# A change to a kernel

A Trainium2 kernel in raw Bass. Each change is traced through the code before it is run; then its result is given, and at the end why.

## The inputs

From the reference program:

~~~python
D_MODEL = 1024
BATCH = 1
SEQ = 512
DEPTH = 2
DEC_BATCH = 1
DEC_SEQ = 512
PAST_LEN = 128
HEAD_DIM = 128
N_MEM = 256
MEM_HEADS = 4
MEM_WIDTH = MEM_HEADS * HEAD_DIM
DIL_GROUPS = ((128, 1), (512, 4), (2048, 16))
DIL_HEADS = 8
DIL_WIDTH = DIL_HEADS * HEAD_DIM
GLA_HEADS = 4
GLA_DK = D_MODEL // 2 // GLA_HEADS
GLA_DV = D_MODEL // GLA_HEADS
GLA_KW = GLA_HEADS * GLA_DK
GLA_VW = GLA_HEADS * GLA_DV
GLA_RANK = 16
GLA_TAU = 16.0
GLA_CHUNK = 64
BRANCH_A = DIL_WIDTH + MEM_WIDTH
BRANCH_B = GLA_VW + MEM_WIDTH
IN_A = 3 * len(DIL_GROUPS) * DIL_WIDTH + MEM_WIDTH + BRANCH_A
IN_B = 2 * GLA_KW + GLA_VW + 2 * GLA_RANK + MEM_WIDTH + BRANCH_B
N_A = (DEPTH + 1) // 2
N_B = DEPTH // 2
EPS = 1e-6
NEG = -1e30
kernel_name = 'hybrid_dilated_gla_memory_encoder'
F32 = jnp.float32
_drawn_inputs = setup_inputs
def setup_inputs(seed: int = 0) -> dict:
    key = jax.random.key(seed)
    ks = jax.random.split(key, 24)
    def w(k, shape, fan_in):
        return jax.random.normal(k, shape, F32) * (fan_in ** -0.5)
    def gain(k, shape):
        return 1.0 + 0.02 * jax.random.normal(k, shape, F32)
    return {
        'x_prompt': jax.random.normal(ks[0], (BATCH, SEQ, D_MODEL), F32),
        'x_sample': jax.random.normal(ks[1], (DEC_BATCH, DEC_SEQ, D_MODEL), F32),
        'mem_prompt': jax.random.normal(ks[2], (BATCH, N_MEM, D_MODEL), F32),
        'mem_sample': jax.random.normal(ks[3], (DEC_BATCH, N_MEM, D_MODEL), F32),
        'a_ln': gain(ks[4], (N_A, D_MODEL)),
        'a_win': w(ks[5], (N_A, D_MODEL, IN_A), D_MODEL),
        'a_mln': gain(ks[6], (N_A, D_MODEL)),
        'a_wmem': w(ks[7], (N_A, D_MODEL, 2 * MEM_WIDTH), D_MODEL),
        'a_wout': w(ks[8], (N_A, BRANCH_A, D_MODEL), BRANCH_A),
        'b_ln': gain(ks[9], (N_B, D_MODEL)),
        'b_win': w(ks[10], (N_B, D_MODEL, IN_B), D_MODEL),
        'b_wg_f': w(ks[11], (N_B, GLA_RANK, GLA_KW), GLA_RANK),
        'b_bg_f': 0.1 * jax.random.normal(ks[12], (N_B, GLA_KW), F32),
        'b_wg_b': w(ks[13], (N_B, GLA_RANK, GLA_KW), GLA_RANK),
        'b_bg_b': 0.1 * jax.random.normal(ks[14], (N_B, GLA_KW), F32),
        'b_onorm': gain(ks[15], (N_B, GLA_DV)),
        'b_mln': gain(ks[16], (N_B, D_MODEL)),
        'b_wmem': w(ks[17], (N_B, D_MODEL, 2 * MEM_WIDTH), D_MODEL),
        'b_wout': w(ks[18], (N_B, BRANCH_B, D_MODEL), BRANCH_B),
        'lnf': gain(ks[19], (D_MODEL,)),
    }
def setup_inputs(seed=0):
    import zlib
    import numpy as np
    out = dict(_drawn_inputs(seed))
    spreads = {}
    factors = {'a_ln': 8.0,
     'a_mln': 8.0,
     'b_ln': 3.149,
     'b_bg_f': 4.2,
     'b_bg_b': 11.96,
     'b_onorm': 55.752,
     'b_mln': 23.995,
     'lnf': 8.049}
    for name, (base, spread) in spreads.items():
        noise = np.random.default_rng([zlib.crc32(name.encode()), seed]).standard_normal(out[name].shape)
        drawn = base * np.exp(spread * noise) if base else spread * noise
        out[name] = __import__('jax').numpy.asarray(drawn.astype(out[name].dtype))
    for name, factor in factors.items():
        out[name] = (out[name] * factor).astype(out[name].dtype)
    return out
~~~

## The kernel

This version passes the check below. Parts that the changes do not touch are left out, as marked.

~~~python
from contextlib import ExitStack
import numpy as np
import concourse.bass as bass
from concourse import mybir
F32 = mybir.dt.float32
F32R = mybir.dt.float32r
U32 = mybir.dt.uint32
ALU = mybir.AluOpType
ACT = mybir.ActivationFunctionType
AX = mybir.AxisListType.X
P = 128
D = 1024
KC = D // P
SEQ = 512
NS = 2
TOK = NS * SEQ
NT = TOK // P
HD = 128
NMEM = 256
MT = NS * NMEM
DIL_HEADS = 8
DIL_W = DIL_HEADS * HD
NG = 3
MEM_HEADS = 4
MEM_W = MEM_HEADS * HD
RES = 4
# ... lines 27 to 29 left out
FC = BRANCH // P
GLA_HEADS = 4
GDV = 256
# ... lines 33 to 55 left out
def need(engine, semaphore, count):
    if not isinstance(count, int) or count > 0:
        engine.wait_ge(semaphore, count)
# ... lines 59 to 64 left out
    act.activation(out, out, ACT.Exp, scale=-0.5).then_inc(root, 1)
# ... lines 66 to 74 left out
def build(nc, A):
    with ExitStack() as top:
        def sb(name, shape, dt=F32, stack=top):
            return stack.enter_context(nc.sbuf_tensor(name, shape, dt))
# ... lines 79 to 88 left out
        z_ps = [ps("z_ps0", 512), ps("z_ps1", 512)]
        s_ps = ps("s_ps", 1024)
        t_ps = ps("t_ps", 1024)
# ... lines 92 to 94 left out
        ones = sb("ones", [P, P])
        gains = sb("gains", [P, 5, KC])
# ... lines 97 to 106 left out
        h_done, hh_done, hl_pool, hl_dve, diag_done, row_done = (
            sem("norm_" + n) for n in ("h_done", "hh_done", "hl_pool", "hl_dve", "diag_done", "row_done"))
        acc_whole = sem("acc_whole")
        x_stored, mt_stored = sem("x_stored"), sem("mt_stored")
        dil_stored = sem("dil_y_stored")
        wv_in = [sem("wv_in0"), sem("wv_in1")]
        k_scratch = scratch("k_scratch", (P, MEM_HEADS, MT))
# ... lines 114 to 119 left out
        def w_view(w, col):
            return w.rearrange("(k p) c -> p k c", p=P)[:, :, bass.ds(col, P)]
        def w_load(sp, w, col, slot, j, nk=KC):
# ... lines 123 to 133 left out
        def unit(pe, j, slot, s, hi, lo, width=SEQ, nk=KC, arrival=None):
# ... lines 135 to 140 left out
            for k in range(nk):
                if arrival is not None:
                    pe.wait_ge(arrival, k + 1)
                pe.matmul(z_ps[s][:, 0:width], w_hi[slot][:, k, :], hi[k][:, tok], start=(k == 0), stop=False)
                pe.matmul(z_ps[s][:, 0:width], w_hi[slot][:, k, :], lo[k][:, tok], start=False, stop=False)
                mm = pe.matmul(z_ps[s][:, 0:width], w_lo[slot][:, k, :], hi[k][:, tok], start=False,
                               stop=(k == nk - 1))
            mm.then_inc(z_ready[s], 1)
        def silu_pair(act, j, outs):
            for s in range(NS):
                act.wait_ge(z_ready[s], j + 1)
                act.activation(outs[s], z_ps[s][:], ACT.Silu).then_inc(z_free[s], 1)
# ... lines 153 to 192 left out
        def op_split_hi(act, j, i, u):
            if i in (0, 5, 6):
                act.wait_ge(raw_in[{0: 2, 5: 3, 6: 4}[i]], 16 * j + 16)
            else:
                act.wait_ge(s_sum, 4 * j + {1: 1, 2: 2, 3: 4, 4: 3}[i])
            need(act, prod, OPS * j + i + 1 - RING)
            act.activation(op_ring(w_hi, u), op_raw[i], ACT.Copy).then_inc(hi_op, 1)
        def op_split_lo(eng, j, i, u):
            eng.wait_ge(hi_op, OPS * j + i + 1)
            eng.tensor_tensor(op_ring(w_lo, u), op_raw[i], op_ring(w_hi, u).bitcast(F32), ALU.subtract).then_inc(lo_op, 1)
        def product(pe, h_hi, h_lo, j, p, i, u, arrival=None):
            out = {0: CHAIN[p], 1: CROSS, 2: CHAIN[p], 3: CROSS, 4: CHAIN[p], 5: SINGLE[p], 6: CHAIN[p]}[i]
            if i == 0 and p in (0, 4):
                need(pe, z_dve, 3 * j)
            if i == 0 and 0 < p < 4:
                need(pe, z_act, 4 * j - 4)
            if i == 1:
                need(pe, z_dve, 3 * j - 2)
            if i in (2, 3, 4):
                pe.wait_ge(z_act, 4 * j + i - 1)
            if i == 5 and p == 0:
                need(pe, z_act, 4 * j)
            if i == 5 and 0 < p < 4:
                need(pe, z_dve, 3 * j)
            if i == 5 and p == 4:
                need(pe, z_act, 4 * j - 4)
            if i == 6:
                pe.wait_ge(z_dve, 3 * j + 2)
            pe.wait_ge(lo_op, OPS * j + i + 1)
            a_hi, a_lo = op_ring(w_hi, u), op_ring(w_lo, u)
            for k in range(4):
                if arrival is not None:
                    arrival(i, k)
                first = k == 0 and i in (0, 1, 5)
                pe.matmul(out, a_hi[:, k, :], h_hi[:, i, k, :], start=first, stop=False, skip_group_check=True)
                pe.matmul(out, a_hi[:, k, :], h_lo[:, i, k, :], start=False, stop=False, skip_group_check=True)
                mm = pe.matmul(out, a_lo[:, k, :], h_hi[:, i, k, :], start=False, stop=(k == 3), skip_group_check=True)
            mm.then_inc(prod, 1)
# ... lines 231 to 233 left out
        def norm_split(tag, xT, acc, gain, hi, lo, first_chunk, st):
            NB, N = 4, NS * KC
            rstd, var, tmp = (sb(f"{tag}_{n}", [P, NT], stack=st) for n in ("rstd", "var", "tmp"))
            diag = sb(f"{tag}_diag", [P, NT, P], stack=st)
# ... lines 238 to 240 left out
            banks = (o_ps, v_ps)
# ... lines 242 to 249 left out
            def low_part(eng, n):
                k, s = n // NS, n % NS
                eng.wait_ge(hh_done, n + 1)
# ... lines 253 to 257 left out
            def _(act):
                root_start(act, rstd[:], var[:], var_done, root, M0)
                split_hi(act, first_chunk, first_chunk // 2, first_chunk % 2)
                for n in range(N):
                    k, s = n // NS, n % NS
                    act.wait_ge(h_done, n + 1)
                    act.activation(hi[:, k, toks[s]], h[n % NB][:], ACT.Copy).then_inc(hh_done, 1)
# ... lines 265 to 267 left out
            def _(pe):
                for t in range(NT):
                    pe.wait_ge(acc_whole, t // 4 + 1)
                    mm = pe.matmul(z_ps[1][:, t:t + 1], acc[0][:, t * P:(t + 1) * P], ones[:, 0:1], start=True,
                                   stop=True)
                mm.then_inc(sum_done, 1)
                for t in range(NT):
                    pe.wait_ge(diag_done, t + 1)
                    pe.matmul(banks[t // 4][:, t % 4 * P:(t % 4 + 1) * P], ones[:], diag[:, t, :], start=True, stop=True)\
                        .then_inc(row_done, 1)
# ... lines 278 to 281 left out
                for n in range(N):
                    k, s = n // NS, n % NS
                    low_part_done(pe, n)
                    pe.matmul(z_ps[s][:], w_hi[slot][:, k, :], hi[:, k, toks[s]], start=(k == 0), stop=False)
                    pe.matmul(z_ps[s][:], w_hi[slot][:, k, :], lo[:, k, toks[s]], start=False, stop=False)
                    mm = pe.matmul(z_ps[s][:], w_lo[slot][:, k, :], hi[:, k, toks[s]], start=False, stop=(k == KC - 1))
                    if k == KC - 1:
                        mm.then_inc(z_ready[s], 1)
            @block.vector
            def _(dve):
# ... lines 292 to 295 left out
                dve.tensor_scalar(var[:], z_ps[1][:, 0:NT], 1.0 / D, EPS, ALU.mult, ALU.add).then_inc(var_done, 1)
                root_refine(dve, rstd[:], var[:], tmp[:], root, step, M0)
                dve.wait_ge(step, 4 * (M0 + 1))
                for t in range(NT):
                    dve.tensor_scalar(diag[:, t, :], ident[:], rstd[:, t:t + 1], None, ALU.mult).then_inc(diag_done, 1)
                split_lo(dve, first_chunk, first_chunk % 2)
                for n in range(N + 2):
                    if n < N:
# ... lines 304 to 306 left out
                        if n < NS:
                            dve.wait_ge(row_done, (s + 1) * NT // NS)
                        out, x, r = h[n % NB][:], xT[:, k, toks[s]], banks[s][:]
                        dve.scalar_tensor_tensor(out=out, in0=x, scalar=gains[:, gain, k:k + 1], in1=r,
                                                 op0=ALU.mult, op1=ALU.mult).then_inc(h_done, 1)
                    if n >= 2 and on_dve(n - 2):
                        low_part(dve, n - 2).then_inc(hl_dve, 1)
                split_lo(dve, first_chunk + 1, (first_chunk + 1) % 2)
            @block.gpsimd
            def _(pool):
                for n in range(N):
                    if not on_dve(n):
                        low_part(pool, n).then_inc(hl_pool, 1)
# ... lines 320 to 330 stand in the diff
            names = [f"row_in{i}" for i in range(NR)] + [f"wk_in{i}" for i in range(MEM_HEADS)] + [
                "turned", "moved0", "moved1", "sq_done", "diag_done", "row_done", "m_row_done", "hs_done", "sums_done", "hh_done",
                "hl_done", "gains_turned", "gains_moved", "mg_done", "kv_done", "kv_moved", "kv_out0", "kv_out1"]
            pro_sems = [nc.alloc_semaphore("pro_" + n) for n in names]
            row_in, wk_in = pro_sems[:NR], pro_sems[NR:NR + MEM_HEADS]
# ... lines 336 to 351 stand in the diff
                eng.wait_ge(hs_done, at + ks)
            def operand_ready(eng, o, b):
                if o in SUMS:
                    eng.wait_ge(sums_done, 2 * SUMS.index(o) + b + 1)
                else:
                    d, s = {0: (0, 0), 3: (1, 1), 5: (1, 0)}[o]
                    scaled_done(eng, d, s, 2 * b + 2)
            @block.sync
            def _(sp):
                def row(t):
                    need(sp, turned, t + 1 - NR)
# ... lines 363 to 382 stand in the diff
                pool.memset(half_col[:], 0.5)
                pool.memset(cell[0][:], 0.0).then_inc(aux_in, 1)
                op_split_lo(pool, 0, 0, 0)
                for n in range(1, 5):
                    weight_sum(pool, 0, n)
                for i in range(1, RING):
                    op_split_lo(pool, 0, i, i)
                for n in range(1, 5):
                    weight_sum(pool, 1, n)
            @block.tensor
            def _(pe):
                def turn(t):
                    pe.wait_ge(row_in[t % NR], 16 * (t // NR) + 16)
                    for b in range(2):
                        need(pe, moved[b], t - 1)
                    dst = (s_ps, t_ps)[t % 2]
                    for k in range(KC):
                        tr = pe.transpose(dst[:, k * P:(k + 1) * P], rows[t % NR][:, k * P:(k + 1) * P], ident[:])
# ... lines 401 to 466 stand in the diff
                    for b in range(2):
# ... lines 468 to 474 stand in the diff
                    if n >= 2:
                        act.wait_ge(kv_out[n % 2], 16 * (n // 2))
                    act.activation(out_row[n % 2], src, ACT.Copy).then_inc(kv_moved, 1)
                    act.wait_ge(kv_moved, n + 1)
# ... lines 479 to 524 stand in the diff
                def row(t):
                    evac(dve, lambda o, i: dve.tensor_copy(o, i), t, 1)
                def variance(g):
                    dve.wait_ge(sq_done, 4 * g + 4)
                    dve.tensor_scalar(var[:, GROUPS[g]], sums[:, GROUPS[g]], 1.0 / D, EPS, ALU.mult, ALU.add).then_inc(var_done, 1)
                def refine(g):
                    c = GROUPS[g]
# ... lines 532 to 538 stand in the diff
                def scale(d, s):
# ... lines 540 to 546 stand in the diff
                        o, i = (a[:, k, :].rearrange("p (r i) -> p r i", r=RES) for a in (o, x))
                        r = banks[s][:].rearrange("p (i r) -> p r i", r=RES)
                        dve.scalar_tensor_tensor(out=o, in0=i, scalar=gains[:, 0, 4 * d + k:4 * d + k + 1], in1=r,
                                                 op0=ALU.mult, op1=ALU.mult).then_inc(hs_done, 1)
                def sums_of(o):
                    for b in range(2):
                        h = slice(2 * b, 2 * b + 2)
                        if o == 1:
                            scaled_done(dve, 0, 1, 2 * b + 2)
                            args = place[1][:, h, :], x12[:, h, :], b11[:, h, :]
# ... lines 557 to 624 stand in the diff
        def outs(qkv, p, c, s, bank, natural):
            tile = qkv[:, PLACE[p][c], s * SEQ:(s + 1) * SEQ]
            if not natural or (p, c) not in ((0, 0), (0, 1), (3, 0)):
                return [(tile, bank)]
            o, b = tile.rearrange("p (i r) -> p i r", r=RES), bank.rearrange("p (r i) -> p i r", r=RES)
            if (p, c) == (0, 0):
                return [(o, b)]
            by = P // 2 // RES
            return [(o[:, 0:by, :], b[:, P - by:P, :]), (o[:, by:P, :], b[:, 0:P - by, :])]
        def evict_act(act, qkv, j, p, i, natural, func=ACT.Copy):
            c, s, bank = {0: (0, 0, CHAIN[p]), 1: (1, 1, CROSS), 2: (0, 1, CHAIN[p]), 6: (1, 0, CHAIN[p])}[i]
            act.wait_ge(prod, OPS * j + i + 1)
            for o, b in outs(qkv, p, c, s, bank, natural):
                part = act.activation(o, b, func)
            part.then_inc(z_act, 1)
        def evict_dve(dve, qkv, j, p, i, natural):
            c, s, bank = {3: (0, 1, CROSS), 4: (1, 1, CHAIN[p]), 5: (0, 0, SINGLE[p])}[i]
            dve.wait_ge(prod, OPS * j + i + 1)
            dve.wait_ge(z_act, 4 * j + {3: 3, 4: 2, 5: 1}[i])
            for o, b in outs(qkv, p, c, s, bank, natural):
                part = dve.tensor_tensor(o, o, b, ALU.add)
            part.then_inc(z_dve, 1)
        def dilated(qkv, work, h_hi, h_lo, y_stored, ended):
            with ExitStack() as st:
                q0, k0 = qkv[:, 0, :], qkv[:, 1, :]
                x = [work[:, s * 8 * 2 * P:(s + 1) * 8 * 2 * P].rearrange("p (t k) -> p t k", t=8) for s in range(NS)]
                v = work[:, 4096:4096 + NG * NT * HD].rearrange("p (g t e) -> p g t e", g=NG, t=NT)
                bias = work[:, 7168:8192].rearrange("p (n k) -> p n k", n=4)
                gate = qkv[:, 2, :]
                mx = sb("mx", [P, 2, 2], stack=st)
                nat = [sb(f"nat{s}", [P, RES, 2], stack=st) for s in range(NS)]
                both = [sb(f"both{s}", [P, 2, RES, 2], stack=st) for s in range(NS)]
                top_, inv = (sb(n, [P, RES], stack=st) for n in ("top", "inv"))
                down, part = (sb(n, [P, 2, RES], stack=st) for n in ("down", "part"))
# ... lines 659 to 669 left out
                TPS = SEQ // P
# ... lines 671 to 677 left out
                def cols(h, p):
                    if h is None:
                        return (QKV_A + p * HD, GATE_A + DIL_W + p * HD)
                    first = [(0, DIL_W), (3 * DIL_W, 4 * DIL_W), (6 * DIL_W, 7 * DIL_W), (2 * DIL_W, 5 * DIL_W),
# ... lines 682 to 684 left out
                def _(sp):
# ... lines 686 to 694 left out
                    sp.dma_start(bias, A["c_bias"]).then_inc(bias_in, 16)
# ... lines 696 to 706 left out
                    for c in range(2):
                        sp.dma_start(w_raw[c][:, 0:KC, :], w_view(A["a_wmem"][0], MEM_W + c * HD)).then_inc(wv_in[c], 16)
                @block.gpsimd
                def _(pool):
# ... lines 711 to 718 left out
                    def factors_out(h, s):
                        pool.wait_ge(fac_done, ordinal(h, s) + 1)
                        pool.dma_start(fac_mem[s].rearrange("(i r) -> i r", r=RES), fac[s][:, 0, :]).then_inc(fac_out, 16)
# ... lines 722 to 724 left out
                    def next_slopes(h):
                        pool.wait_ge(max_done, NT * h + NT)
                        pool.tensor_tensor(bias.rearrange("p r k -> p (r k)"), bias.rearrange("p r k -> p (r k)"),
                                           half_col[:].to_broadcast([P, 8 * P]), ALU.mult).then_inc(bias_ready, 1)
# ... lines 729 to 756 left out
                def _(pe):
# ... lines 758 to 776 left out
                    def turn_probs(h, n):
                        which, half = n // 2, n % 2
# ... lines 779 to 797 left out
                    def weighted_values(h, s):
# ... lines 799 to 808 left out
                        for r in range(TPS):
                            for g in (1, 2):
                                mm = pe.matmul(o_ps[:, r * P:(r + 1) * P], v[:, g, s * TPS + r, :],
# ... lines 812 to 837 left out
                def _(act):
                    def exps(h, n):
                        s, t = 1 - n // TPS, n % TPS
                        act.wait_ge(neg_done, NT * h + n + 1)
                        act.activation(x[s][:, t, :], x[s][:, t, :], ACT.Exp, bias=nat[s][:, t, 0:1],
                                       accum_out=nat[s][:, t, 1:2])
                        act.activation(x[s][:, TPS + t, :], x[s][:, TPS + t, :], ACT.Exp, bias=both[s][:, 1, t, 0:1],
                                       accum_out=both[s][:, 1, t, 1:2]).then_inc(exp_done, 1)
# ... lines 846 to 848 left out
                    def move_probs(h, n):
                        which, half = n // 2, n % 2
# ... lines 851 to 1219 left out
        def memory_b(hi, lo, mix_stored, mix_count, y_stored, spare):
            i, tag = 1, "b"
            with ExitStack() as st:
# ... lines 1223 to 1244 left out
                Q, K, V, G = range(MEM_C)
# ... lines 1246 to 1340 left out
                def _(act):
# ... lines 1342 to 1359 left out
                    def move(h, n):
# ... lines 1361 to 1372 left out
                        if c == Q:
                            out, src = q[:, s * SEQ:(s + 1) * SEQ], z_ps[s][:]
                        else:
                            out, src = (kT if c == K else vT)[:, s * NMEM:(s + 1) * NMEM], z_ps[s][:, 0:NMEM]
# ... lines 1377 to 1414 left out
                def _(dve):
# ... lines 1416 to 1457 left out
                    def memory_rows(b):
                        for k in range(b * KC // 2, (b + 1) * KC // 2):
                            if k % 2 == 0:
                                dve.wait_ge(mh_in[k // 2], 16 if k else 32)
                            need(dve, ml_done, k - 1)
                            dve.scalar_tensor_tensor(out=m_g[k % 2][:], in0=m_hat[:, k, :], scalar=gains[:, 2 * i + 1, k:k + 1],
                                                     in1=m_row[:], op0=ALU.mult, op1=ALU.mult)\
                                .then_inc(mg_done, 1)
                            dve.wait_ge(mh_done, k + 1)
                            dve.tensor_tensor(m_lo[:, k, :], m_g[k % 2][:], m_hi[:, k, :].bitcast(F32), ALU.subtract)\
                                .then_inc(ml_done, 1)
                    def head(h, before, last):
                        for n in range(2 * MEM_C):
# ... lines 1471 to 1478 left out
                            if n == 7:
                                dve.wait_ge(vtr_done, h + 1)
                                need(dve, pv_done, NS * h)
                                dve.tensor_copy(v[:], v_ps[:].rearrange("p (t e) -> p t e", e=HD)).then_inc(v_ready, 1)
# ... lines 1483 to 1499 left out
        def output_projection(i, xT, acc, acc_last, y_a, y_b, st):
# ... lines 1501 to 1509 left out
            sq_done, acc_done = sem(f"{tag}out_sq_done"), sem(f"{tag}out_acc_done")
# ... lines 1511 to 1537 left out
            def _(pool):
# ... lines 1539 to 1543 left out
                def add(c, b):
                    pool.wait_ge(sq_done, c + 1)
# ... lines 1546 to 1565 left out
            def _(pe):
# ... lines 1567 to 1569 left out
                def step(b, f):
                    pe.wait_ge(lo_done, C0 + b + 1)
                    pe.wait_ge(yl, f + 1)
                    for s in range(NS):
# ... lines 1574 to 1576 left out
                        mm = pe.matmul(out, w_lo[(C0 + b) % 2][:, f, :], y_hi[f][:, tok], start=False, stop=(f == FC - 1))
                        if f == FC - 1:
                            mm.then_inc(z_ready[s], 1)
# ... lines 1580 to 1590 left out
            def _(act):
                act.preload_act_table_set("natural_log_exp_and_others")
                for f in range(FC):
# ... lines 1594 to 1596 left out
                    act.activation(y_hi[f], y_raw[f % NB][:], ACT.Copy).then_inc(yh, 1)
                def square(c, b):
# ... lines 1599 to 1605 left out
                    act.activation(out[:], xT[:, c, :] if isinstance(c, int) else xT[:, bass.ds(c, 1), :].rearrange(
                        "p o t -> p (o t)"), ACT.Square).then_inc(sq_done, 1)
# ... lines 1608 to 1619 left out
            def _(dve):
# ... lines 1621 to 1625 left out
                def pair(d2, end, first=False):
                    for n in range(4):
                        if first and n == 2:
                            split_lo(dve, C0 + 2, C0 % 2, nk=FC)
                        b, s = n // 2, n % 2
                        if s == 0 and not first and not (end and b == 1):
# ... lines 1632 to 1636 left out
                        z = first_banks[b][s] if first else z_ps[s][:]
                        if last_stage:
                            dve.tensor_tensor(out, z, res[:, b, s * SEQ:(s + 1) * SEQ], ALU.add).then_inc(z_free[s], 1)
                        else:
                            out, z = out.rearrange("p (i r) -> p i r", r=RES), z.rearrange("p (r i) -> p i r", r=RES)
                            dve.tensor_tensor(out, out, z, ALU.add).then_inc(z_free[s], 1)
                pair(0, False, first=True)
                with dve.Fori(1, PAIRS - 1) as d2:
                    pair(d2, False)
                pair(PAIRS - 1, True)
        mem_stored = [dil_stored, sem("mem_stored1")]
        gla = make_gla(nc, A, locals())
        with ExitStack() as layer:
            qkv = sb("qkv", [P, 8, TOK], stack=layer)
# ... lines 1651 to 1666 stand in the diff
            h_parts = sb("b_parts", [P, 2 * KC, TOK], F32R, stack=layer)
            hi, lo = h_parts[:, 0:KC, :], h_parts[:, KC:2 * KC, :]
            with ExitStack() as inner:
                sb("xb_home", [P, KC, TOK], stack=inner)
                acc = [sb(f"xb_acc{b}", [P, TOK], stack=inner) for b in range(2)]
                with ExitStack() as st:
                    y_b = sb("ay_b", [P, 2 * FC - 2 * KC, TOK], F32R, stack=st)
                    output_projection(0, xb, *acc, h_parts, y_b, st)
# ... lines 1675 to 1680 left out
        with ExitStack() as layer:
# ... lines 1682 to 1687 left out
            final_norm(nc, A, xb, acc, sb, sem, ident, ones, s_ps, t_ps, o_ps, z_ps, acc_whole, sum_done,
                       var_done, root, step)
def final_norm(nc, A, xT, acc, sb, sem, ident, ones, s_ps, t_ps, o_ps, z_ps, acc_whole, sum_done, var_done, root,
               step):
    with ExitStack() as st:
# ... lines 1693 to 1695 left out
        rows = [sb(f"f_rows{i}", [P, D], stack=st) for i in range(3)]
        g_in, g_done, g_moved, turned, moved = (sem("f_" + n) for n in ("g_in", "g_done", "g_moved", "turned", "moved"))
# ... lines 1698 to 1702 left out
        def _(act):
            root_start(act, rstd[:], var[:], var_done, root, M0)
            for b in range(2):
                act.wait_ge(g_done, b + 1)
                act.activation(gain[:, b * 512:(b + 1) * 512], z_ps[b][:], ACT.Copy).then_inc(g_moved, 1)
        @block.tensor
        def _(pe):
            for t in range(NT):
                pe.wait_ge(acc_whole, NS + t // 4 + 1)
                mm = pe.matmul(o_ps[:, t:t + 1], acc[0][:, t * P:(t + 1) * P], ones[:, 0:1], start=True, stop=True)
            mm.then_inc(sum_done, 1)
# ... lines 1714 to 1723 left out
        def _(dve):
# ... lines 1725 to 1728 left out
            dve.tensor_scalar(var[:], o_ps[:, 0:NT], 1.0 / D, EPS, ALU.mult, ALU.add).then_inc(var_done, 1)
# ... lines 1730 to 1732 left out
            for t in range(NT):
                dve.wait_ge(turned, t + 1)
                need(dve, stored[t % 3], 16 * (t // 3))
                dve.scalar_tensor_tensor(out=rows[t % 3][:], in0=turn_ps[t % 2][:], scalar=rstd[:, t:t + 1],
                                         in1=gain[:], op0=ALU.mult, op1=ALU.mult).then_inc(moved, 1)
        @block.sync
        def _(sp):
            sp.dma_start(grow[:], A["lnf"].rearrange("(o d) -> o d", o=1)).then_inc(g_in, 16)
            for t in range(NT):
                out = A["y_prompt" if t < SEQ // P else "y_sample"][0]
                i = t % (SEQ // P)
                sp.wait_ge(moved, t + 1)
                sp.dma_start(out[i * P:(i + 1) * P, :], rows[t % 3][:]).then_inc(stored[t % 3], 16)
            for b in range(3):
                sp.wait_ge(stored[b], 16 * len(range(b, NT, 3)))
def make_gla(nc, A, env):
    sb, sem, unit, w_load = env["sb"], env["sem"], env["unit"], env["w_load"]
    split_hi, split_lo, silu_pair = env["split_hi"], env["split_lo"], env["silu_pair"]
    z_ps, s_ps, t_ps, o_ps, v_ps = env["z_ps"], env["s_ps"], env["t_ps"], env["o_ps"], env["v_ps"]
    z_ready, z_free, ident, ones = env["z_ready"], env["z_free"], env["ident"], env["ones"]
# ... lines 1753 to 1757 left out
    TPS = SEQ // P
    QS = float(GDK) ** -0.5
    Q, K, V, G = 0, 1, 2, 4
    SLOTS = 2 * GLA_C
    FW, BW = 0, 1
    ST = TPS - 1
    def stage(hi, lo, gate, y_stored):
        with ExitStack() as st:
# ... lines 1766 to 1777 left out
            S = buf("S", [P, 2, NS, ST, GDV])
# ... lines 1779 to 1810 left out
            def _(sp):
                sp.dma_start(masks[:], A["c_masks"]).then_inc(c_in, 16)
                sp.dma_start(starts[:], A["c_starts"][:, 0:SEQ]).then_inc(c_in, 16)
# ... lines 1814 to 1830 left out
            def _(pool):
                pool.memset(wg[:], 0.0).then_inc(wg_zero, 1)
                for d, n in enumerate(("b_bg_f", "b_bg_b")):
                    pool.dma_start(bg[:, d, :], A[n][0].rearrange("(h p) -> p h", p=P)).then_inc(bg_in, 16)
# ... lines 1835 to 1839 left out
                def operands(h, n):
# ... lines 1841 to 1845 left out
                    pool.tensor_tensor(E[n % 2][:, 0, :], E[n % 2][:, 0, :], a[:], ALU.mult).then_inc(op_done, 1)
                def squares(h, s):
# ... lines 1848 to 1879 left out
            def _(pe):
                def gates(h):
                    pe.wait_ge(wg_in, 32 * h + 32)
                    need(pe, kd_ready, 2 * h)
                    for d, dst in enumerate((s_ps, t_ps)):
                        for s in range(NS):
                            mm = pe.matmul(dst[:, toks(s)], wg[:, d, :], lrT[:, toks(s)], start=True, stop=True)
                        mm.then_inc(x_done, 1)
                def level(h, i):
# ... lines 1889 to 1902 left out
                    for t in range(NT):
                        tok = slice(t * P, (t + 1) * P)
                        mm = pe.matmul(dst[:, tok], a[:, tok], c[:, tok], start=True, stop=True)
# ... lines 1906 to 1924 left out
                def states(h, r):
# ... lines 1926 to 1932 left out
                    for d in range(2):
                        t = s * TPS + (i if d == FW else TPS - 1 - i)
                        mm = pe.matmul(dst[:, d * GDV:(d + 1) * GDV], kd[:, d, t, :], v[:, t, :], start=True, stop=True)
                    mm.then_inc(st_mm, 1)
                def outputs(h, s):
                    for f, dst in enumerate((o_ps, v_ps)):
# ... lines 1939 to 1944 left out
                        for i in range(TPS):
# ... lines 1946 to 1948 left out
                            mm = pe.matmul(dt, v[:, t, cols], att[:, t, :], start=(i == 0), stop=False,
                                           skip_group_check=True)
                            if i > 0:
                                mm = pe.matmul(dt, S[:, FW, s, i - 1, cols], qi[:, 0, tok], start=False,
# ... lines 1953 to 2311 left out
~~~

## The check

Each version is built for the chip and then run in the instruction-level simulator with its race detector on. The run must end, and the outputs must be finite and agree with the reference within bounds. A version can fail by a data race, a semaphore race, a deadlock, NaN or inf, wrong values, a read of memory that it has not written, or a refusal by the build. The simulator fills memory that was never written with NaN and refuses most reads of bytes that still belong to an earlier tile.

## Change 1, to the kernel above

~~~diff
--- before.py
+++ after.py
@@ -320,11 +320,12 @@
         def prologue(xa, qkv, h_hi, h_lo, early, st):
             NR, NM = 4, MT // P
             N = NT + NM
-            rows, wk = [a[:] for a in early[:NR]], [a[:] for a in early[NR:]]
+            rows, mg, wk = [a[:] for a in early[:NR]], early[NR:NR + 2], [a[:] for a in early[NR + 2:]]
             mt = qkv[:, 4:8, :].rearrange("p a (b i) -> p (a b) i", b=2)
             sums, rstd, var, tmp = (sb(f"an_{n}", [P, N], stack=st) for n in ("sums", "rstd", "var", "tmp"))
             diag = sb("an_diag", [P, NT, P], stack=st)
             out_row = [y[:, b * SEQ:(b + 1) * SEQ] for b in range(2)]
+            squares = qkv[:, 0, :]
             gain_rows = [(A[n] if n == "lnf" else A[n][0]).rearrange("(k p) -> k p", p=P)
                          for n in ("a_ln", "a_mln", "b_ln", "b_mln", "lnf", "b_onorm")]
             NGR = 5 * KC + 2
@@ -336,16 +337,14 @@
             (turned, moved0, moved1, sq_done, diag_done, row_done, m_row_done, hs_done, sums_done, hh_done, hl_done,
              gains_turned, gains_moved, mg_done, kv_done, kv_moved, kv_out0, kv_out1) = pro_sems[NR + MEM_HEADS:]
             moved, kv_out = (moved0, moved1), (kv_out0, kv_out1)
-            srcs = [(A[n][0], i) for n in ("x_prompt", "x_sample") for i in range(SEQ // P)]
-            srcs += [(A[n][0], i) for n in ("mem_prompt", "mem_sample") for i in range(NMEM // P)]
+            srcs = [(A[n][0], i) for n in ("mem_prompt", "mem_sample") for i in range(NMEM // P)]
+            srcs += [(A[n][0], i) for n in ("x_prompt", "x_sample") for i in range(SEQ // P)]
             GROUPS = [slice(0, 4), slice(4, 8), slice(8, 12)]
             banks = (o_ps, v_ps)
             x11, x12, x21, x22 = (xa[:, 4 * d:4 * d + 4, s * SEQ:(s + 1) * SEQ] for d in range(2) for s in range(NS))
             b11 = qkv[:, 2:4, :].rearrange("p a (b i) -> p (a b) i", b=2)
             place = [b11, x11, b11, x22, x12, x21, x21]
             SUMS = [1, 2, 4, 6]
-            HIGH = [0, 5, 1, 2, 3, 4, 6]
-            LOW = [0, 5, 1, 2, 3, 4, 6]
             block = st.enter_context(nc.Block())
             def scaled_done(eng, d, s, ks):
                 at = {(0, 0): 0, (1, 0): 4, (0, 1): 8, (1, 1): 12}[d, s]
@@ -363,20 +362,26 @@
                     need(sp, sq_done, t + 1 - NR)
                     a, i = srcs[t]
                     sp.dma_start(rows[t % NR], a[i * P:(i + 1) * P, :]).then_inc(row_in[t % NR], 16)
+                def key_weights(h):
+                    sp.dma_start(wk[h], w_view(A["a_wmem"][0], h * HD)).then_inc(wk_in[h], 16)
                 sp.dma_start(ident[:], A["c_ident"]).then_inc(ident_in, 16)
-                for t in range(NT):
+                for t in range(NM):
                     row(t)
+                key_weights(0)
+                for t in range(NM, N):
+                    row(t)
+                    if t == NM + 3:
+                        key_weights(1)
                 pair_load(sp, A["a_win"][0], (0, DIL_W), 0)
-                for t in range(NT, N):
-                    row(t)
-                for h in range(MEM_HEADS):
-                    sp.dma_start(wk[h], w_view(A["a_wmem"][0], h * HD)).then_inc(wk_in[h], 16)
+                key_weights(2)
+                key_weights(3)
                 for b in range(2):
-                    sp.wait_ge(moved[b], N)
+                    sp.wait_ge(moved[b], NM)
                 sp.dma_start(mt_scratch, mt).then_inc(mt_stored, 16)
                 pair_load(sp, A["a_win"][0], (3 * DIL_W, 4 * DIL_W), 1)
                 for b in range(2):
                     sp.wait_ge(kv_out[b], 16 * (3 - b))
+                sp.wait_ge(mt_stored, 16)
             @block.gpsimd
             def _(pool):
                 pool.memset(ones[:], 1.0).then_inc(aux_in, 1)
@@ -401,66 +406,78 @@
                     tr.then_inc(turned, 1)
                 def spread(s):
                     for t in range(4):
-                        pe.wait_ge(diag_done, 4 * s + t + 1)
-                        pe.matmul(banks[s][:, t * P:(t + 1) * P], ones[:], diag[:, 4 * s + t, :], start=True, stop=True)\
+                        pe.wait_ge(diag_done, NM + 4 * s + t + 1)
+                        pe.matmul(banks[s][:, t * P:(t + 1) * P], ones[:], diag[:, 4 * (1 - s) + t, :], start=True, stop=True)\
                             .then_inc(row_done, 1)
                 def one(i):
-                    product(pe, h_hi, h_lo, 0, 0, i, i,
-                            arrival=lambda o, k: pe.wait_ge(hl_done, 2 * LOW.index(o) + k // 2 + 1))
-                def keys(h):
-                    pe.wait_ge(wk_in[h], 16)
-                    need(pe, kv_moved, h)
-                    out = (s_ps, t_ps)[h % 2]
-                    for k in range(KC):
+                    product(pe, h_hi, h_lo, 0, 0, i, i, arrival=lambda o, k: pe.wait_ge(hl_done, 2 * o + k // 2 + 1))
+                def keys(h, half):
+                    if half == 0:
+                        pe.wait_ge(wk_in[h], 16)
+                    if half == 0 and h == 0:
+                        pe.wait_ge(gains_moved, 2)
+                    if half == 0 and h == 1:
+                        pe.wait_ge(mg_done, KC)
+                        pe.wait_ge(kv_moved, 1)
+                    if half == 0 and h > 1:
+                        pe.wait_ge(kv_moved, h)
+                    for k in range(4 * half, 4 * half + 4):
                         if h == 0:
                             pe.wait_ge(mg_done, k + 1)
-                        mm = pe.matmul(out[:, 0:MT], wk[h][:, k, :], mt[:, k, :], start=(k == 0), stop=(k == KC - 1))
-                    mm.then_inc(kv_done, 1)
+                        mm = pe.matmul(z_ps[h % 2][:], wk[h][:, k, :], mg[k // 4][:, k % 4, :], start=(k == 0),
+                                       stop=(k == KC - 1))
+                    if half == 1:
+                        mm.then_inc(kv_done, 1)
                 pe.wait_ge(ident_in, 16)
                 pe.wait_ge(aux_in, 1)
-                for t in range(4):
+                for t in range(NM):
                     turn(t)
                 pe.wait_ge(const_in, 16 * 6)
                 pe.transpose(z_ps[0][:, 0:NGR], diag[0:NGR, NT - 1, :], ident[0:NGR, 0:NGR]).then_inc(gains_turned, 1)
-                for t in range(4, 6):
-                    turn(t)
-                spread(0)
+                for m in range(NM):
+                    pe.wait_ge(diag_done, m + 1)
+                    pe.matmul(z_ps[1][:, m * P:(m + 1) * P], ones[:], diag[:, m, :], start=True, stop=True).then_inc(m_row_done, 1)
+                turn(4)
+                turn(5)
+                keys(0, 0)
                 turn(6)
                 turn(7)
+                keys(0, 1)
+                turn(8)
+                spread(0)
+                turn(9)
+                keys(1, 0)
+                turn(10)
+                turn(11)
+                keys(1, 1)
+                keys(2, 0)
                 spread(1)
-                for t in range(NT, N):
-                    turn(t)
-                pe.wait_ge(gains_moved, 2)
+                keys(2, 1)
+                keys(3, 0)
+                keys(3, 1)
+                pe.wait_ge(kv_moved, MEM_HEADS)
                 one(0)
-                for m in range(NM):
-                    pe.wait_ge(diag_done, NT + m + 1)
-                    pe.matmul(z_ps[1][:, m * P:(m + 1) * P], ones[:], diag[:, m, :], start=True, stop=True).then_inc(m_row_done, 1)
                 for b in range(2):
                     pe.wait_ge(moved[b], N)
                 for i in range(1, OPS):
                     one(i)
-                    if i <= MEM_HEADS:
-                        keys(i - 1)
             def evac(eng, copy, t, half):
                 eng.wait_ge(turned, t + 1)
                 src, ks = (s_ps, t_ps)[t % 2][:, half * 512:(half + 1) * 512], slice(4 * half, 4 * half + 4)
-                if t >= NT:
-                    out, src = mt[:, ks, (t - NT) * P:(t - NT + 1) * P], src.rearrange("p (k i) -> p k i", k=4)
+                if t < NM:
+                    out, src = mt[:, ks, t * P:(t + 1) * P], src.rearrange("p (k i) -> p k i", k=4)
                 else:
-                    s, i0 = t // 4, t % 4 * (P // RES)
+                    s, i0 = (t - NM) // 4, (t - NM) % 4 * (P // RES)
                     out = xa[:, ks, s * SEQ:(s + 1) * SEQ].rearrange("p k (r i) -> p k r i", r=RES)[:, :, :, i0:i0 + P // RES]
                     src = src.rearrange("p (k i r) -> p k r i", k=4, r=RES)
                 copy(out, src).then_inc(moved[half], 1)
             @block.scalar
             def _(act):
-                def row(t, both=False):
+                def row(t):
                     act.wait_ge(row_in[t % NR], 16 * (t // NR) + 16)
                     need(act, sq_done, t)
-                    act.activation(y[:], rows[t % NR], ACT.Square, accum_out=sums[:, t:t + 1]).then_inc(sq_done, 1)
+                    act.activation(squares, rows[t % NR], ACT.Square, accum_out=sums[:, t:t + 1]).then_inc(sq_done, 1)
                     evac(act, lambda o, i: act.activation(o, i, ACT.Copy), t, 0)
-                    if both:
-                        act.wait_ge(moved[1], t)
-                        evac(act, lambda o, i: act.activation(o, i, ACT.Copy), t, 1)
                 def start(g):
                     root_start(act, rstd[:, GROUPS[g]], var[:, GROUPS[g]], var_done, root, g)
                 def high(o):
@@ -468,7 +485,7 @@
                         operand_ready(act, o, b)
                         if o == 4:
                             act.wait_ge(turned, N)
-                        if o == 6:
+                        if o in (5, 6):
                             act.wait_ge(kv_done, MEM_HEADS)
                         act.activation(h_hi[:, o, 2 * b:2 * b + 2, :], place[o][:, 2 * b:2 * b + 2, :], ACT.Copy).then_inc(hh_done, 1)
                 def out(n, src, dst):
@@ -479,46 +496,47 @@
                     act.dma_start(dst, out_row[n % 2]).then_inc(kv_out[n % 2], 16)
                 def keys_out(h):
                     act.wait_ge(kv_done, h + 1)
-                    out(h + 1, (s_ps, t_ps)[h % 2][:, 0:MT], k_scratch[:, h, :])
+                    out(h + 1, z_ps[h % 2][:], k_scratch[:, h, :])
                 for i, g in enumerate(gain_rows):
                     act.dma_start(diag[i * KC:i * KC + g.shape[0], NT - 1, :], g).then_inc(const_in, 16)
                 act.preload_act_table_set("natural_log_exp_and_others")
-                for t in range(5):
+                for t in range(NM):
                     row(t)
                 start(0)
-                for t in range(5, NT):
-                    row(t)
-                start(1)
-                high(0)
-                row(NT, True)
-                op_split_hi(act, 0, 0, 0)
-                row(NT + 1, True)
-                high(5)
-                row(NT + 2, True)
-                op_split_hi(act, 0, 1, 1)
-                row(NT + 3, True)
-                start(2)
-                high(1)
-                op_split_hi(act, 0, 2, 2)
-                evict_act(act, qkv, 0, 0, 0, True)
-                op_split_hi(act, 0, 3, 3)
+                row(4)
+                row(5)
                 act.wait_ge(m_row_done, NM)
                 out(0, z_ps[1][:], m_row_scratch)
+                row(6)
+                row(7)
+                start(1)
+                row(8)
+                row(9)
+                keys_out(0)
+                row(10)
+                row(11)
+                start(2)
+                high(0)
+                op_split_hi(act, 0, 0, 0)
+                high(1)
+                op_split_hi(act, 0, 1, 1)
+                keys_out(1)
+                op_split_hi(act, 0, 2, 2)
                 high(2)
+                op_split_hi(act, 0, 3, 3)
+                high(3)
                 op_split_hi(act, 0, 4, 4)
+                high(4)
+                keys_out(2)
+                keys_out(3)
+                high(5)
+                evict_act(act, qkv, 0, 0, 0, True)
+                op_split_hi(act, 0, 5, 5)
+                high(6)
                 evict_act(act, qkv, 0, 0, 1, True)
-                high(3)
-                keys_out(0)
-                op_split_hi(act, 0, 5, 5)
+                op_split_hi(act, 0, 6, 6)
                 evict_act(act, qkv, 0, 0, 2, True)
-                high(4)
-                keys_out(1)
-                op_split_hi(act, 0, 6, 6)
-                keys_out(2)
-                op_split_hi(act, 1, 0, 7)
-                keys_out(3)
-                high(6)
-                for i in range(1, 4):
+                for i in range(4):
                     op_split_hi(act, 1, i, 7 + i)
             @block.vector
             def _(dve):
@@ -532,7 +550,7 @@
                     root_refine(dve, rstd[:, c], var[:, c], tmp[:, c], root, step, g)
                     dve.wait_ge(step, 4 * g + 4)
                     if g == 2:
-                        dve.wait_ge(row_done, 4)
+                        dve.wait_ge(m_row_done, NM)
                     for t in range(4):
                         dve.tensor_scalar(diag[:, 4 * (g % 2) + t, :], ident[:], rstd[:, 4 * g + t:4 * g + t + 1], None, ALU.mult)\
                             .then_inc(diag_done, 1)
@@ -540,7 +558,7 @@
                     dve.wait_ge(row_done, 4 * s + 4)
                     if d == 0:
                         for b in range(2):
-                            dve.wait_ge(moved[b], 4 * s + 4)
+                            dve.wait_ge(moved[b], NM + 4 * s + 4)
                     x = (x11, x12, x21, x22)[2 * d + s]
                     for k in range(4):
                         o = b11 if (d, s) == (0, 0) else x
@@ -557,68 +575,76 @@
                         if o == 2:
                             scaled_done(dve, 1, 1, 2 * b + 2)
                             dve.wait_ge(sums_done, b + 1)
-                            dve.wait_ge(hl_done, 2 * LOW.index(0) + b + 1)
+                            dve.wait_ge(hl_done, b + 1)
                             args = place[2][:, h, :], x22[:, h, :], place[1][:, h, :]
                         if o == 4:
                             dve.wait_ge(hs_done, 12 + 2 * b + 2)
                             args = place[4][:, h, :], x22[:, h, :], x12[:, h, :]
                         if o == 6:
                             dve.wait_ge(sums_done, 2 + b + 1)
-                            dve.wait_ge(hl_done, 2 * LOW.index(5) + b + 1)
+                            dve.wait_ge(hl_done, 2 * 5 + b + 1)
                             args = place[6][:, h, :], x21[:, h, :], place[2][:, h, :]
                         dve.tensor_tensor(*args, ALU.subtract).then_inc(sums_done, 1)
-                def lows(o, parts=(0, 1)):
-                    for b in parts:
-                        dve.wait_ge(hh_done, 2 * HIGH.index(o) + b + 1)
+                def lows(o):
+                    for b in range(2):
+                        dve.wait_ge(hh_done, 2 * o + b + 1)
                         h = slice(2 * b, 2 * b + 2)
                         dve.tensor_tensor(h_lo[:, o, h, :], place[o][:, h, :], h_hi[:, o, h, :].bitcast(F32), ALU.subtract)\
                             .then_inc(hl_done, 1)
-                def memory_rows():
-                    dve.wait_ge(kv_moved, 1)
-                    dve.wait_ge(mt_stored, 16)
-                    for k in range(KC):
-                        dve.scalar_tensor_tensor(out=mt[:, k, :], in0=mt[:, k, :], scalar=gains[:, 1, k:k + 1], in1=z_ps[1][:],
-                                                 op0=ALU.mult, op1=ALU.mult).then_inc(mg_done, 1)
+                def memory_rows(ks):
+                    dve.wait_ge(m_row_done, NM)
+                    for b in range(2):
+                        dve.wait_ge(moved[b], NM)
+                    for k in ks:
+                        dve.scalar_tensor_tensor(out=mg[k // 4][:, k % 4, :], in0=mt[:, k, :], scalar=gains[:, 1, k:k + 1],
+                                                 in1=z_ps[1][:], op0=ALU.mult, op1=ALU.mult).then_inc(mg_done, 1)
                 dve.memset(eps_col[:], EPS).then_inc(eps_set, 1)
-                for t in range(4):
+                for t in range(NM):
                     row(t)
-                variance(0)
-                row(4)
-                refine(0)
-                row(5)
-                row(6)
                 dve.wait_ge(gains_turned, 1)
                 dve.tensor_copy(gains[:].rearrange("p a k -> p (a k)"), z_ps[0][:, 0:5 * KC]).then_inc(gains_moved, 1)
                 dve.tensor_copy(onorm[:], z_ps[0][:, 5 * KC:NGR]).then_inc(gains_moved, 1)
                 dve.wait_ge(gains_moved, 2)
-                scale(0, 0)
+                variance(0)
+                refine(0)
+                row(4)
+                row(5)
+                memory_rows(range(0, 4))
+                row(6)
+                memory_rows(range(4, KC))
                 row(7)
                 variance(1)
+                row(8)
+                refine(1)
+                row(9)
+                scale(0, 0)
+                row(10)
+                row(11)
+                variance(2)
                 scale(1, 0)
-                refine(1)
+                refine(2)
                 lows(0)
                 scale(0, 1)
                 sums_of(1)
-                lows(5)
-                variance(2)
+                lows(1)
                 scale(1, 1)
-                refine(2)
-                lows(1)
                 sums_of(2)
                 lows(2)
-                memory_rows()
                 lows(3)
                 sums_of(4)
                 lows(4)
+                lows(5)
                 sums_of(6)
-                evict_dve(dve, qkv, 0, 0, 3, True)
+                lows(6)
                 dve.wait_ge(lo_op, RING)
                 op_split_lo(dve, 0, 5, 5)
+                evict_dve(dve, qkv, 0, 0, 3, True)
+                op_split_lo(dve, 0, 6, 6)
                 evict_dve(dve, qkv, 0, 0, 4, True)
-                op_split_lo(dve, 0, 6, 6)
-                lows(6)
+                for i in range(2):
+                    op_split_lo(dve, 1, i, 7 + i)
                 evict_dve(dve, qkv, 0, 0, 5, True)
-                for i in range(4):
+                for i in range(2, 4):
                     op_split_lo(dve, 1, i, 7 + i)
             return pro_sems
         PLACE = [(0, 1), (2, 3), (4, 5), (6, 7), (6, 2)]
@@ -1651,16 +1677,16 @@
             y_stored = dil_stored
             work = sb("work", [P, KC * TOK], stack=layer)
             with ExitStack() as st:
-                rows, wk = [], []
+                rows, mg, wk = [], [], []
                 with ExitStack() as first:
                     for t in range(2):
                         sb(f"ah_four{t}", [P, 4, 4, SEQ], stack=first)
                         rows += [sb(f"rows{2 * t + b}", [P, D], stack=first) for b in range(2)]
-                        sb(f"ah_sixth{t}", [P, 4, SEQ], stack=first)
+                        mg.append(sb(f"mg{t}", [P, 4, SEQ], stack=first))
                         wk += [sb(f"wk{2 * t + b}", [P, KC, P], stack=first) for b in range(2)]
                 h_hi, h_lo = (sb(n, [P, OPS, 4, SEQ], F32R, stack=st) for n in ("ah_hi", "ah_lo"))
                 with ExitStack() as inner:
-                    pro_sems = prologue(work[:].rearrange("p (k t) -> p k t", k=KC), qkv, h_hi, h_lo, rows + wk, inner)
+                    pro_sems = prologue(work[:].rearrange("p (k t) -> p k t", k=KC), qkv, h_hi, h_lo, rows + mg + wk, inner)
                 dil_sems = dilated(qkv, work, h_hi, h_lo, y_stored, pro_sems)
             xb = memory_a(qkv, work, y_stored, 16 * DIL_HEADS, y_stored, dil_sems + strassen_sems)
         with ExitStack() as layer:
~~~

### Trace

1. Hunks in order.
- 320: `early` now yields `mg` (two tiles); `squares = qkv[:, 0, :]`.
- 336: `srcs` puts memory rows first (t 0..3), x rows at t 4..11; `HIGH`, `LOW` are removed.
- 363, sync: new load order, `key_weights`, `mt` store after `moved[b] >= 4`, final `mt_stored` wait.
- 401, tensor: `spread` offsets, `keys` in halves into `z_ps[h % 2]` reading `mg`, new order.
- `evac` indices; Square output goes to `squares`.
- 468: `kv_done` wait also for o == 5.
- 479: `keys_out` reads `z_ps`; new scalar order.
- 532, 540, 557: vector waits renumbered; `memory_rows` writes `mg`; new vector order.
- 1651: `ah_sixth{t}` becomes `mg{t}`.

2. Aliasing. The `first` tiles are freed before `h_hi`, `h_lo` (7 × 8 KiB each). Per t: 32 KiB `ah_four`, rows 2 × 4, `mg` 8, `wk` 2 × 4, total 56 KiB. The waits `turned >= N` at o == 4 and `kv_done` at o == 6 match this layout: operand 4 lies on rows, 5 on `mg`, 6 on `wk`. So `h_hi[:, 4..6]` covers rows0/1, mg0, wk0/1, and `h_lo[:, 4..6]` covers rows2/3, mg1, wk2/3.
- `high(5)` overwrites mg0: it waits `kv_done >= 4`, raised by `keys(3, 1)`, which follows the last reader `keys(3, 0)`. `lows(5)` overwrites mg1 after `hh_done >= 11`, which follows that wait.
- `high(4)` overwrites rows0/1: `turned >= 12` covers the transposes. The Squares of t = 8, 9 are covered by `need(act, sq_done, t)` at t = 11 (count 11). `lows(4)` overwrites rows2/3: vector passed `variance(2)`, `sq_done >= 12`.
- `mg` is written under its own name by `memory_rows` for k 0..7 before `keys` reads: h = 0 waits `mg_done >= k + 1`.

3. `diag` and groups. g = 0 (memory) writes slots 0..3, `diag_done` 1..4; g = 1 (prompt) slots 4..7, counts 5..8; g = 2 (sample) slots 0..3, counts 9..12. The memory matmuls wait m + 1 and read slot m. `spread(0)` waits 5..8 and reads 4..7; `spread(1)` waits 9..12 and reads 0..3. Reuse of slots 0..3 waits `m_row_done >= 4`. Slot 7 holds the gain rows until the transpose; vector waits `gains_turned` before any `refine`. Indices agree.

4. `moved`. With `both` gone, scalar alone raises `moved0` and vector alone `moved1`, 12 each. `scale(0, s)` waits 8 and 12, the last x rows being t = 7 and t = 11. `scale(1, s)` follows on the same engine, after those waits. `turn(t)` waits `t - 1`, the evacuation of t − 2 from the same bank.

5. `z_ps[0]`. Gains transpose, then two vector copies (`gains_moved` 2), then `keys(0, 0)`, which waits 2. Between its halves only `turn(6)`, `turn(7)` run, into `s_ps`, `t_ps`; the open group's bank is untouched. `keys_out(0)` waits `kv_done >= 1` and makes `kv_moved` 2; `keys(2, 0)` waits `kv_moved >= 2`. `keys(3, 0)` waits 3, from `keys_out(1)`. Ordered.

6. `z_ps[1]` writers. `keys(1, 0)` waits `mg_done >= 8` and `kv_moved >= 1`, so both readers have finished.

7. `z_ps[1]` readers: are scalar and vector kept apart? Scalar runs `act.wait_ge(m_row_done, NM)` then `out(0, z_ps[1][:], m_row_scratch)`, after its `row(5)`. Vector runs `memory_rows(range(0, 4))` after its `row(5)`, with `in1=z_ps[1][:]`. Its waits are now `m_row_done >= 4` and `moved[b] >= 4`. The removed block held `dve.wait_ge(kv_moved, 1)`, which put these reads after the scalar copy.
- Is vector after scalar by another path? Vector's `row(5)` waits `turned >= 6`; `turn(5)` needs `moved >= 4`, scalar's `row(3)`. Vector's `row(6)` needs `turn(6)`, `moved0 >= 5`, scalar's `row(4)`. Both are earlier than `out(0)`.
- Is scalar after vector? `out(0)` follows waits on `turned >= 6`, `var_done`, `m_row_done`; none implies `mg_done`.
- Both engines are released by the same event, `turn(5)`, then each does one evacuation and reads the whole of `z_ps[1]`, all 128 partitions. The Trainium skill, "PSUM — Partial Sum Buffer", states that two engines on one bank and quadrant at once raise a collision, ScalarE read against VectorE read included. This pair is unordered on every schedule.

8. `mt` store. It waits `moved[b] >= 4`; `memory_rows` now only reads `mt`. Later writes to `qkv[:, 4:8]` are outside the printed prologue: its evictions use p = 0, `PLACE[0] = (0, 1)`. The sync queue ends with the `mt_stored` wait. Block-end handling is left out.

9. `squares` in `qkv[:, 0, :]`, 1024 wide like a row. Successive Squares are ordered by `need(act, sq_done, t)`. `evict_act(..., 0, True)` writes the same place later, after `start(2)` on `var_done`, which follows `sq_done >= 12`. `b11` is `qkv[:, 2:4]`, disjoint. Moving off `y` frees `out_row`.

10. Last key read against products. `kv_moved` counts: `out(0)` 1, `keys_out(0..3)` 2..5. `pe.wait_ge(kv_moved, MEM_HEADS)` is 4, so `z_ps[0]` is free, but `keys_out(3)` may still read `z_ps[1]`. `CHAIN`, `CROSS`, `SINGLE` are left out. In the old code `one(0)` followed `gains_moved >= 2` and ran beside `z_ps[1]` writes, which fits `z_ps[0]`. Product 5 waits `hl_done >= 11`, after `high(5)`, which follows `keys_out(3)` and its `kv_moved >= 5` wait. Products 1..4 cannot be placed from the printed lines.

11. Counts of `hh_done`, `hl_done`. Both engines now run o = 0..6 in order, so 2o + b + 1 holds. `sums_of(2)` waits `b + 1` (lows 0); `sums_of(6)` waits 11 + b (lows 5). `high(3)` waits `hs_done` 14, 16, from `scale(1, 1)`.

12. Deadlock? Memory matmuls need `refine(0)`, which needs `gains_turned` (earlier on tensor) and `start(0)` (after scalar row 3). `keys(0, 1)` needs `mg_done` 8 after vector `row(6)`; `turn(6)` precedes. `spread(0)` needs `refine(1)` after vector `row(8)`; `turn(8)` precedes. `keys_out(0)` precedes scalar `row(10)`, and `keys(0, 1)` is long past. Sync issues `key_weights(0)` before row 4 and `key_weights(1)` after row 7, waiting on nothing later. `op_split_hi(act, 0, 0, 0)` needs `pair_load` after row 11, which needs `turned >= 8`. `keys(2, 0)` needs `wk_in[2]`, issued after that load. `lo_op >= RING` and the ring waits depend on `RING`, left out; with the old order implying 5, split 5 needs `prod >= 1`, available after `kv_moved` 4 and `lows(0)`. No cycle appears.

13. Weighing. Indices, counts and aliasing close. The one fault found is step 7: scalar and vector reading bank `z_ps[1]` with no ordering, a wait dropped by this change, met early in the prologue. It is read against read, so the data in memory is not altered and the outcome turns on the bank conflict being reported. Step 10 adds an unplaced possibility of the same kind. The forecast is failure by a PSUM bank conflict between `out(0, z_ps[1][:], ...)` and `memory_rows`.

Verdict before the run: it fails with a data race (chance of passing: 30 in 100).

### Result

The version failed with a data race.

~~~text
PsumBankConflict: PSUM bank conflict (core 0): DVE READ(z_ps1) and the earlier Activation READ(z_ps1) both use PSUM bank 1, partitions 0-31, and nothing orders them: the earlier instruction is Activation instruction #21 and engine DVE is only synchronized with Activation instructions through #16.
Prior Instruction I-522 : ACT Activation wait:S[pro_m_row_done]>=4 out=[dt.float32@y_set:[[1024, 128], [1, 512]]] in=[dt.float32@z_ps1_set:[[512, 128], [1, 512]], 0, 1, 0] func=ActivationFunctionType.Copy  update:S[pro_kv_moved]++1
Current Instruction I-688 : DVE TensorScalarPtr wait:S[pro_moved1]>=4 out=[dt.float32@mg0_set:[[2048, 128], [1, 512]]] in=[dt.float32@qkv_set+4096:[[8192, 128], [1, 512]], dt.float32@gains_set+8:[[40, 128], [1, 1]], dt.float32@z_ps1_set:[[512, 128], [1, 512]]] op0=AluOpType.mult reverse0=False op1=AluOpType.mult reverse1=False apply_transpose=False is_tensor_scalar_addr=False is_scalar_tensor_tensor=True is_tensor_tensor_scan=False negate_second_output=False  update:S[pro_mg_done]++1
~~~

## Trying a fix

Step 7 found this. I-522, Activation #21 waiting `pro_m_row_done` >= 4, is `out(0, z_ps[1][:], m_row_scratch)`; I-688 is the first `memory_rows` read. Vector is synchronized only through Activation #16, because change 1 removed `dve.wait_ge(kv_moved, 1)`. Restoring that wait orders the pair.

~~~diff
--- before.py
+++ after.py
@@ -593,4 +593,5 @@
                             .then_inc(hl_done, 1)
                 def memory_rows(ks):
+                    dve.wait_ge(kv_moved, 1)
                     dve.wait_ge(m_row_done, NM)
                     for b in range(2):
~~~

The first `kv_moved` increment completes the scalar read of `z_ps[1]`, so both `memory_rows` calls follow it. No cycle arises: `out(0, ...)` needs `turn(5)` and the memory-row matmuls, all before `keys(0, 0)`. Step 10's products remain a risk, but the old order makes `z_ps[1]` unlikely for products 0 to 4, and product 5 follows `keys_out(3)`. A fault in omitted lines could still appear. Chance of passing: 86 in 100.

The patched version passed the check.

The run confirms that the restored `dve.wait_ge(kv_moved, 1)` closes the reported conflict and that no deadlock or second fault appears in the simulator; the patched version was not run on a chip. The patch cures the fault: it puts the vector reads of `z_ps[1]` after the scalar read and keeps the rest of change 1. The forecast's view of products 0 to 4 is an inference, because `CHAIN` and `CROSS` are left out.

## Why change 1 failed

The rule is in the Trainium skill, "PSUM — Partial Sum Buffer": two engines on one bank and quadrant at once collide, ScalarE read against VectorE read included. Before the change, `dve.wait_ge(kv_moved, 1)` kept the vector reads behind the scalar copy. A chip would be harmed whenever the reads overlap (not run): that page reports status 1004 and wrong values for colliding readers, here the memory scale row feeding `mg` and `m_row_scratch`.

The trace in hindsight. The forecast of the trace was right, and step 7 decided it. Step 13's remark that memory is unaltered holds for the bank, but the skill page says the readers' results can be wrong. Step 2 inferred the aliasing from allocation order, step 10 rested on the left-out `CHAIN`, `CROSS`, `SINGLE`, and step 12 inferred `RING` from the printed order. The patched version keeps `pe.wait_ge(kv_moved, MEM_HEADS)`, a count that does not cover the read in `keys_out(3)`. Step 10's doubt about that read raised no report in the simulator; neither did the aliasing nor the ring waits.

To carry over. When a change removes or replaces a wait before a PSUM access, check whether the old wait also kept that access apart from another engine's access to the same bank and quadrant. There a ScalarE read and a VectorE read need ordering as much as a write and a read do.
